# A change to a kernel

A Trainium2 kernel in raw Bass. Each change is traced through the code before it is run; then its result is given, and at the end why.

## The inputs

From the reference program:

~~~python
D_MODEL = 1024
BATCH = 1
SEQ = 512
DEPTH = 1
N_META = 16
CONV_WIDTH = 3
D_CONV = D_MODEL
CONV_GROUPS = 16
SB_HEAD_DIM = 64
SB_HEADS = 16
D_ATTN = SB_HEADS * SB_HEAD_DIM
N_BRANCH = 2
D_IN = 3 * D_CONV + 3 * D_ATTN + N_BRANCH * D_MODEL
D_FF = 2816
Q_BLOCK = 128
RMS_EPS = 1e-6
CHUNK = 64
SSM_WIDTH = 1024
SSM_GROUP = 16
SSM_GROUPS = SSM_WIDTH // SSM_GROUP
SSM_STATE = 64
DT_MIN = 1e-3
DT_MAX = 1e-1
MLA_HEADS = 16
QK_NOPE = 64
QK_ROPE = 32
V_HEAD = 64
Q_LORA = 256
KV_LORA = 256
MLA_WIDTH = MLA_HEADS * V_HEAD
ROPE_BASE = 10000.0
EPS = 1e-6
IN_SPLITS = (SSM_WIDTH, SSM_WIDTH, Q_LORA, KV_LORA, QK_ROPE, MLA_WIDTH, D_MODEL, D_MODEL)
IN_WIDTH = sum(IN_SPLITS)
_drawn_inputs = setup_inputs
def setup_inputs(seed=0):
    out = dict(first_inputs(seed))
    for name, value in second_inputs(seed + 1).items():
        if name != "x":
            out[name + "_2"] = value
    return out
def setup_inputs(seed=0):
    import zlib
    import numpy as np
    out = dict(_drawn_inputs(seed))
    spreads = {}
    factors = {'b_gate': 8.0,
     'b_ada_2': 6.686,
     'g_pre_2': 8.0,
     'ssm_log_dt_2': 34.12,
     'ssm_a_re_2': 64.0,
     'ssm_a_im_2': 24.296,
     'ssm_b_re_2': 36.664,
     'ssm_b_im_2': 37.4,
     'ssm_c_re_2': 35.4,
     'ssm_c_im_2': 37.784,
     'b_glu_2': 62.835,
     'g_q_norm_2': 8.0,
     'g_kv_norm_2': 8.0,
     'g_post_2': 50.31}
    for name, (base, spread) in spreads.items():
        noise = np.random.default_rng([zlib.crc32(name.encode()), seed]).standard_normal(out[name].shape)
        drawn = base * np.exp(spread * noise) if base else spread * noise
        out[name] = __import__('jax').numpy.asarray(drawn.astype(out[name].dtype))
    for name, factor in factors.items():
        out[name] = (out[name] * factor).astype(out[name].dtype)
    return out
~~~

## The kernel

This version passes the check below. Parts that the changes do not touch are left out, as marked.

~~~python
from contextlib import ExitStack
import concourse.bass as bass
from concourse import mybir
import numpy as np
F32 = mybir.dt.float32
F32R = mybir.dt.float32r
I32 = mybir.dt.int32
ALU = mybir.AluOpType
ACT = mybir.ActivationFunctionType
AX = mybir.AxisListType
P = 128
D = 1024
DT = D // P
META = 16
SEQ = 512
# ... lines 16 to 21 left out
FF = 2816
FT = FF // P
# ... lines 24 to 32 left out
N_U = N_END1
# ... lines 34 to 49 left out
T_DOWN = T_UP + 2 * FT
T_U = T_DOWN + DT
T_SSM = T_U + DT
# ... lines 53 to 66 left out
GROUPS, GP, NS = 64, 16, 64
SUB = 8
NC = SEQ // SUB
PAIRS = GROUPS // 2
PT_ = PAIRS // DT
GT = GROUPS // DT
LATT = 256 // P
# ... lines 74 to 104 left out
def as_lin(x):
    return x if isinstance(x, Lin) else Lin(x)
def val(x):
    return as_lin(x).value
# ... lines 109 to 113 left out
def nth(turn):
    return (as_lin(turn) // 2).value
# ... lines 116 to 125 stand in the diff
    for j in range(unroll):
        body(Lin(j))
    if steps > unroll:
        with eng.Fori(1, steps // unroll) as i:
            for j in range(unroll):
                body(Lin(j, unroll, i))
def halves(ap):
    return ap.rearrange("p (h t) -> p h t", h=2)
def build(nc, weights, cond, params, tokens, bmat, cmat, positions, out):
    ctx = ExitStack()
    with ctx:
        def sem(name):
            return ctx.enter_context(nc.semaphore(name))
# ... lines 139 to 141 left out
        UNIT = DT * L1 * 4
# ... lines 143 to 145 left out
        U = [40960 + UNIT * k for k in range(9)]
# ... lines 147 to 164 left out
        QS = [sb("QS0", [P, L1], A1, F32R), sb("QS1", [P, L1], A1 + 2112, F32R)]
# ... lines 166 to 181 left out
        IDENT = sb("IDENT", [P, P], M2)
# ... lines 183 to 189 left out
        NP = params.shape[1]
        PRM = sb("PRM", [P, NP], M2 + 3360)
# ... lines 192 to 200 left out
        V = [40960 + 16384 * k for k in range(9)]
# ... lines 202 to 204 left out
        X2H, X2L = tile2("X2H", 0), tile2("X2L", 1)
# ... lines 206 to 228 left out
        def places(start, end):
            at = [start]
            def place(name, shape, dt=F32):
                size = 4 * int(np.prod(shape[1:]))
                t = sb(name, shape, at[0], dt)
                at[0] += -(-size // 32) * 32
                assert at[0] <= end, name
                return t
            return place, at
        place, at5 = places(V[5], V[6])
        UT = place("UT", [P, 2, SUB, NC])
        tk0 = place("TK0", [P, GT, P])
        BT = place("BT", [P, 2, PT_ * P])
        BPR = place("BPR", [P, PT_, SUB, GP])
        BPI = place("BPI", [P, PT_, SUB, GP])
        TK = [tk0, sb("TK1", [P, GT, P], V[5])]
        tables_at = U[3] + 2 * FT * SEQ * 4
        assert tables_at + 4 * PAIRS * (4 * 8 + SUB + 1) == M1
        place, _ = places(tables_at, M1)
# ... lines 248 to 251 left out
        PWI = place("PWI", [P, PAIRS, SUB + 1])
        place, _ = places(M3 + 160 + 2048, 212800)
        PWR = place("PWR", [P, PAIRS, SUB + 1])
        MAG, COS, SIN, FR, FI = (place(f"PAR{i}", [P, PAIRS]) for i in range(5))
# ... lines 256 to 261 stand in the diff
        TU2 = place("TU2", [P, PAIRS])
        TUW = place("TUW", [P, 2, 4 * PAIRS])
        place, _ = places(U[1], U[2])
        CM = place("CM", [P, 2, PAIRS, GP])
        NCI = place("NCI", [P, PAIRS, GP])
        K1 = place("K1", [P, PT_, SUB + 1, GP])
        K2 = place("K2", [P, PT_, SUB + 1, GP])
        CQR = place("CQR", [P, PT_, SUB + 1, GP])
        CQI = place("CQI", [P, PT_, SUB + 1, GP])
# ... lines 271 to 288 stand in the diff
        VR = place("VR", [P, PT_, NC])
# ... lines 290 to 293 left out
        SR = [place(f"SR{k}", [P, PT_, NC + 1]) for k in range(2)]
        SI = [place(f"SI{k}", [P, PT_, NC + 1]) for k in range(2)]
        place, at8 = places(V[2], V[3])
        LQH = place("LQH", [P, LATT * S2], F32R)
        LQL = place("LQL", [P, LATT * S2], F32R)
        LKH = place("LKH", [P, LATT * S2], F32R)
        LKL = place("LKL", [P, LATT * S2], F32R)
        place, at9 = places(V[5], V[6])
# ... lines 302 to 306 left out
        place, at10 = places(V[8], M2)
        TAB = place("TAB", [P, S2])
        RO = place("RO", [P, S2])
# ... lines 310 to 321 left out
        mod_dram = nc.dram_tensor("mod_dram", (2, 24 * P), F32).ap()
# ... lines 323 to 328 stand in the diff
        Z = nc.alloc_psum_tensor("Z", [P, 1536], F32)
# ... lines 330 to 332 left out
        JV = [halves(j[:])[:, :, 0:HALF] for j in J]
# ... lines 334 to 338 left out
        (a_bada, a_gpre2, a_gpost2, a_glat, a_bglu, a_are, a_aim, a_ldt, a_d, a_inv, a_sgn) = (PARAM[k] for k in (
            "b_ada", "g_pre_2", "g_post_2", "g_lat", "b_glu", "a_re", "a_im", "log_dt", "ssm_d", "inv_freq", "sign"))
# ... lines 341 to 347 left out
        read_out = [sem(f"read_out{s}") for s in range(2)]
# ... lines 349 to 359 left out
        xl_ready = sem("xl_ready")
        t_ready = sem("t_ready")
        h_ready = sem("h_ready")
# ... lines 363 to 398 left out
        mat_landed = sem("mat_landed")
# ... lines 400 to 406 left out
        ut_copied = sem("ut_copied")
        u_stored = [sem(f"u_stored{k}") for k in range(2)]
# ... lines 409 to 412 left out
        cq_ready = sem("cq_ready")
# ... lines 414 to 421 stand in the diff
        g_done = sem("g_done")
# ... lines 423 to 426 left out
        tk_zeroed = sem("tk_zeroed")
# ... lines 428 to 477 left out
        def _(sp):
            sp.dma_start(PRM[:], params).then_inc(in_landed, 16)
# ... lines 480 to 515 left out
            for m in range(DT):
                load_one(N_OUT + 2 + 2 * m)
                load_one(N_OUT + 3 + 2 * m)
# ... lines 519 to 524 stand in the diff
            store_mod(2 * D + 4 * P, 4 * P, DT + 2)
# ... lines 526 to 528 left out
            stream(N_UP + 8, N_U)
            for m in range(3):
# ... lines 531 to 545 stand in the diff
            def load_us(half):
                for k in range(2):
                    sp.wait_ge(u_stored[k], val(16 * (2 * half + 2)))
                g = slice(half * GROUPS // 2, (half + 1) * GROUPS // 2)
                src = u_dram.rearrange("(g p) j c -> j p g c", p=GP)
                for j in range(SUB):
                    sp.dma_start(US[j * GP:(j + 1) * GP, g], src[j][:, g]).then_inc(us_landed[half], 16)
            for m in range(3, DT):
# ... lines 554 to 571 stand in the diff
                if positive(m - 1):
                    sp.wait_ge(y_done, val(m - 1))
                sp.wait_ge(tk_zeroed, m % 2 + 1)
# ... lines 575 to 592 stand in the diff
            def store_gate(m):
# ... lines 594 to 636 left out
        def _(pe):
# ... lines 638 to 814 left out
            def up(i):
                first = i.reg is None and i.base == 0
                job(N_UP + 2 * i, T_UP + 2 * i, XH, XL, xl_ready if first else None, DT, start=LIVE, half=HALFK)
                real(N_UP + 2 * i + 1, T_UP + 2 * i + 1)
# ... lines 819 to 846 left out
            def job2(n, t, xh, xl, ready=None, before=0):
                n, t = as_lin(n), as_lin(t)
                s, o = n % SPLIT, J[t % 2]
                pe.wait_ge(read_out[slot(t)], nth(t))
                pe.wait_ge(w_lo, val(n + 1))
                for k in range(8):
                    w = slice(k * P, (k + 1) * P)
                    if ready is not None:
                        pe.wait_ge(ready, before + k + 1)
                    for i, (ws, xs) in enumerate(((WH, xh), (WH, xl), (WL, xh))):
                        mm = pe.matmul(o[:, 0:S2], ws[:, s, w], xs[:, k * S2:(k + 1) * S2],
                                       start=(k == 0 and i == 0), stop=(k == 7 and i == 2))
                mm.then_inc(job_done, 1)
# ... lines 860 to 877 stand in the diff
                mm.then_inc(bt_turned, 1)
                pe.wait_ge(read_out[slot(t + 1)], nth(t + 1))
# ... lines 880 to 885 stand in the diff
                        at = 512 * (g % 2) + P * (g // 2)
                        mm = pe.matmul(J[(t + 1) % 2][0:GP, at:at + P], bb[r, PT_ * m + pr],
# ... lines 888 to 901 left out
            def turn_y(m):
# ... lines 903 to 905 left out
                for i in range(SUB):
                    for x in range(2):
                        r = half_rows(x)
# ... lines 909 to 919 stand in the diff
                if positive(m):
# ... lines 921 to 948 left out
            pe.wait_ge(xl_ready, 3 * DT + LATT)
            def attend(m):
# ... lines 951 to 965 left out
                def up(j, turn, xh, xl):
                    pe.wait_ge(read_out[slot(turn)], nth(turn))
                    for k in range(LATT):
                        w = slice((LATT * j + k) * P, (LATT * j + k + 1) * P)
                        for i, (ws, xs) in enumerate(((WH, xh), (WH, xl), (WL, xh))):
                            mm = pe.matmul(J[turn % 2][:, 0:S2], ws[:, s, w], xs[:, k * S2:(k + 1) * S2],
                                           start=(k == 0 and i == 0), stop=(k == LATT - 1 and i == 2))
                    return mm
                pe.wait_ge(w_lo, val(n + 1))
                up(0, t, LQH, LQL).then_inc(up_done, 1)
                up(1, t + 1, LQH, LQL).then_inc(up_done, 1)
# ... lines 977 to 1063 left out
        def _(act):
            def split_hi(n):
                n = as_lin(n)
                if n.base >= N_LAST:
                    return
                act.wait_ge(w_landed[n % RAW], val(16 * (n // RAW) + 16))
                if positive(n - SPLIT + 1):
                    act.wait_ge(job_done, val(n - SPLIT + 1))
                act.activation(WH[:, n % SPLIT, :], WR[:, n % RAW, :], ACT.Copy).then_inc(w_hi, 1)
# ... lines 1073 to 1226 left out
            for m in range(DT):
# ... lines 1228 to 1233 left out
                if m == 0:
                    act.activation(DTT[:], PRM[:, a_ldt:a_ldt + PAIRS], ACT.Exp).then_inc(trig_out, 1)
# ... lines 1236 to 1241 left out
            def pre_norm_hi(q, e, count):
                for m in range(DT):
                    act.wait_ge(h_ready, val(count * DT + m + 1))
# ... lines 1245 to 1248 left out
                    act.activation(XH[:, m * L1 + LIVE:(m + 1) * L1], [CT, VT][m % 2][:, 0:KEPT], ACT.Copy)\
                       .then_inc(xh_ready, 1)
# ... lines 1251 to 1256 stand in the diff
                if positive(3 * i):
                    act.wait_ge(fconv_step, val(3 * i))
                act.activation(halves(PP[:, 0:KEPT]), JK[as_lin(t) % 2], ACT.Copy).then_inc(read_out[t % 2], 1)
                split_hi(n + 4)
                act.wait_ge(fconv_step, val(3 * i + 3))
                if i.base or i.reg is not None:
                    act.wait_ge(read_out[slot(t - 1)], nth(t - 1) + 1)
# ... lines 1264 to 1270 stand in the diff
                while n < down_slots_after(m):
                    split_hi(n)
                    n += 1
                if m % 4 == 3:
                    act.wait_ge(job_done, val(N_DOWN + FT * (m + 1) // 8))
# ... lines 1276 to 1284 left out
            def result2(n, t):
                act.wait_ge(job_done, val(as_lin(n) + 1))
                return J[as_lin(t) % 2][:, 0:S2]
            for m in range(DT):
                act.wait_ge(h_ready, val(DT + m + 1))
                square2(Q_PRE2 + m, H[:, m * L1 + META:(m + 1) * L1])
            root(4, S2)
            for m in range(DT):
# ... lines 1293 to 1305 stand in the diff
                if positive(m):
                    act.wait_ge(b_done, val(m))
                act.activation(BT[:].rearrange("p x n -> p (x n)"), J[t % 2][:], ACT.Copy)\
                   .then_inc(read_out[t % 2], 1)
                act.wait_ge(g_done, val(m + 1))
                if positive(16 * SUB * m):
                    act.wait_ge(tk_landed, val(16 * SUB * m))
# ... lines 1313 to 1318 stand in the diff
                               ZT[:].rearrange("p (i c) -> p i c", i=SUB), ACT.Copy)\
                   .then_inc(yg_ready, 1)
            for m in range(DT):
# ... lines 1322 to 1329 stand in the diff
                    kernel_out(m + 1)
# ... lines 1331 to 1335 left out
            for k in range(4):
# ... lines 1337 to 1342 left out
                if k == 2:
                    act.wait_ge(trig_in, 2)
                    act.activation(TAB[:], TAB[:], ACT.Sin, scale=PRM[:, a_sgn:a_sgn + 1]).then_inc(trig_out, 1)
# ... lines 1346 to 1351 left out
            for k in range(4):
# ... lines 1353 to 1357 left out
                dst = (LQH, LKH)[k // LATT]
# ... lines 1359 to 1466 left out
        def _(dve):
            def split_lo(n):
                n = as_lin(n)
                if n.base >= N_LAST:
                    return
                dve.wait_ge(w_hi, val(n + 2))
                dve.tensor_tensor(WL[:, n % SPLIT, :], WR[:, n % RAW, :], WH[:, n % SPLIT, :].bitcast(F32),
                                  ALU.subtract).then_inc(w_lo, 1)
# ... lines 1475 to 1510 left out
            def q_lo(m, t):
                dve.wait_ge(qk_hi, val(2 * m + 1))
                for x in range(2):
                    r, other = slice(64 * x, 64 * x + 64), slice(64 - 64 * x, P - 64 * x)
                    ins = dve.scalar_tensor_tensor(out=halves(QS[x][other]), in0=JV[as_lin(t) % 2][r], scalar=0.125,
# ... lines 1516 to 1657 left out
            def link(ins):
                steps[0] += 1
                ins.then_inc(setup, 1)
                dve.wait_ge(setup, steps[0])
            def mul(o, x, y):
                link(dve.tensor_tensor(o, x, y, ALU.mult))
            def add(o, x, y, op=ALU.add):
                link(dve.tensor_tensor(o, x, y, op))
            def cmul(o_r, o_i, a_r, a_i, b_r, b_i, t1, t2):
                mul(t1, a_r, b_r)
                mul(t2, a_i, b_i)
                add(o_r, t1, t2, ALU.subtract)
                mul(t1, a_r, b_i)
                mul(t2, a_i, b_r)
                add(o_i, t1, t2)
# ... lines 1673 to 1679 left out
            def parameters(part):
                if part == 0:
# ... lines 1682 to 1685 left out
                    dve.nop().then_inc(trig_in, 1)
                if part == 2:
# ... lines 1688 to 1690 left out
                    mul(ABR[:], MAG[:], COS[:])
                    mul(ABI[:], MAG[:], SIN[:])
                    mul(PT1[:], are, are)
                    mul(PT2[:], aim, aim)
# ... lines 1695 to 1701 stand in the diff
                    mul(FR[:], FR[:], DEN[:])
                    mul(PT1[:], ABI[:], are)
                    mul(PT2[:], NUM[:], aim)
                    add(FI[:], PT1[:], PT2[:], ALU.subtract)
                    mul(FI[:], FI[:], DEN[:])
                    link(dve.memset(PWR[:, :, 0:1], 1.0))
# ... lines 1708 to 1722 stand in the diff
                split_lo(n + 4)
                dve.wait_ge(sq_done, val(Q_MIX + m + 1))
                dve.nop().then_inc(read_out[t % 2], 1)
# ... lines 1726 to 1731 left out
            def add_normed(f, stride, g, r, count, start):
                for m in range(DT):
                    s = slice(m * L1 + start, (m + 1) * L1)
                    tmp = [CT, VT][m % 2][:, 0:L1 - start]
                    if m >= 2:
                        dve.wait_ge(h_ready, val(count * DT + m - 1))
                    dve.scalar_tensor_tensor(out=tmp, in0=f[:, (m + 1) * stride - (L1 - start):(m + 1) * stride],
                                             scalar=PRM[:, g + m:g + m + 1], in1=r,
                                             op0=ALU.mult, op1=ALU.mult).then_inc(t_ready, 1)
                    dve.wait_ge(t_ready, val(count * DT + m + 1))
                    dve.tensor_tensor(H[:, s], H[:, s], tmp, ALU.add).then_inc(h_ready, 1)
# ... lines 1743 to 1746 left out
            dve.wait_ge(h_ready, DT)
            normed(H, g_pref, 2, r, 1, LIVE)
            def up(i):
                n, t = N_UP + 2 * i, T_UP + 2 * i
                split_lo(n + 3)
                dve.wait_ge(read_out[slot(t)], nth(t) + 1)
                if positive(i):
                    dve.wait_ge(gelu_done, val(i))
                taps(i, cw_ffn, FT, fconv_step, SEQ, META - LIVE)
                split_lo(n + 4)
                dve.wait_ge(job_done, val(n + 2))
                dve.wait_ge(gelu_done, val(i + 1))
                if positive(i):
                    dve.wait_ge(f_lo, val(i))
                dve.tensor_tensor(CT[:, 0:SEQ], J[(t + 1) % 2][:, 0:SEQ], VT[:, 0:SEQ], ALU.mult)\
                   .then_inc(read_out[(t + 1) % 2], 1)
                dve.wait_ge(f_hi, val(i + 1))
                low(FL[:, cols(i * SEQ, SEQ)], CT[:, 0:SEQ], FH[:, cols(i * SEQ, SEQ)]).then_inc(f_lo, 1)
            repeat(dve, FT, 2, up)
            n = N_DOWN + SPLIT - 1
            for m in range(DT):
# ... lines 1768 to 1770 left out
                if m == 0:
                    dve.wait_ge(cm_landed, 16)
                    dve.tensor_scalar(NCI[:], CM[:, 1], -1.0, None, ALU.mult).then_inc(nci_ready, 1)
                dve.wait_ge(sq_done, val(Q_FFN + m + 1))
                dve.nop().then_inc(read_out[(T_DOWN + m) % 2], 1)
# ... lines 1776 to 1778 left out
            dve.wait_ge(job_done, N_U)
# ... lines 1780 to 1785 left out
            def root2(e, last, count):
                dve.wait_ge(sq_summed, val(last))
                r = RB[:, e % 2, 0:S2]
                dve.tensor_scalar(r, Z[:, 0:S2], 1.0 / count, EPS, ALU.mult, ALU.add).then_inc(r_step, 1)
# ... lines 1790 to 1793 left out
            dve.wait_ge(h_ready, 2 * DT)
            r = root2(4, Q_PRE2 + DT, D)
            def low2(m):
                dve.wait_ge(xh_ready, val(2 * DT + m + 1))
                s = slice(m * S2, (m + 1) * S2)
                dve.scalar_tensor_tensor(out=X2L[:, s], in0=[CT, VT][m % 2][:, 0:S2], scalar=MB[:, m:m + 1],
                                         in1=X2H[:, s].bitcast(F32), op0=ALU.add, op1=ALU.subtract).then_inc(xl_ready, 1)
            for x in range(2):
                dve.wait_ge(cq_stored[x], 16 * DT)
            for m in range(DT):
                if m >= 2:
                    dve.wait_ge(xl_ready, val(2 * DT + m - 1))
                dve.scalar_tensor_tensor(out=[CT, VT][m % 2][:, 0:S2], in0=H[:, m * L1 + META:(m + 1) * L1],
                                         scalar=GG[:, m:m + 1], in1=r, op0=ALU.mult, op1=ALU.mult).then_inc(xf_ready, 1)
                if m:
                    low2(m - 1)
# ... lines 1810 to 1846 stand in the diff
                        link(dve.memset(SI[k][:, :, 0:1], 0.0))
                    for x in range(2):
                        r, w = slice(64 * x, 64 * x + 64), [64, GROUPS, GP]
# ... lines 1850 to 1860 stand in the diff
                cmul(WC[:], WS[:], WAR_[:, ps].unsqueeze(3).to_broadcast(w4), WAI[:, ps].unsqueeze(3).to_broadcast(w4),
                     WBR[:, ps].unsqueeze(2).to_broadcast(w4), WBI[:, ps].unsqueeze(2).to_broadcast(w4),
                     VR[:].rearrange("p a (b c) -> p a b c", b=8), VI[:].rearrange("p a (b c) -> p a b c", b=8))
                link(dve.tensor_copy(MT[:], MAG[:, ps].unsqueeze(2).to_broadcast([P, PT_, NC])))
                link(dve.memset(MT[:, :, 0:1], 0.0))
                wc, ws = (x[:].rearrange("p a b c -> p a (b c)") for x in (WC, WS))
                dve.wait_ge(b_done, val(m + 1))
                br, bi = (Z[:, 512 * (m % 2) + PT_ * NC * x:512 * (m % 2) + PT_ * NC * (x + 1)]
                          .rearrange("p (a c) -> p a c", a=PT_) for x in range(2))
                mul(V1[:], br, wc)
                mul(V2[:], bi, ws)
                add(VR[:], V1[:], V2[:])
                mul(V1[:], bi, wc)
                mul(V2[:], br, ws)
                add(VI[:], V1[:], V2[:], ALU.subtract)
                flat = [x[:].rearrange("p a c -> p (a c)") for x in (MT, VR, VI, V1, V2)]
                link(dve.tensor_tensor_scan(flat[3], flat[0], flat[1], 0.0, ALU.mult, ALU.add))
                link(dve.tensor_tensor_scan(flat[4], flat[0], flat[2], 0.0, ALU.mult, ALU.add))
                if positive(m - 1):
                    dve.wait_ge(y_done, val(m - 1))
                mul(VR[:], V1[:], wc)
                mul(VI[:], V2[:], ws)
                add(SR[m % 2][:, :, 1:], VR[:], VI[:], ALU.subtract)
                mul(VR[:], V1[:], ws)
# ... lines 1885 to 1894 stand in the diff
                split_lo(N_LAT + 3 + k)
                dve.wait_ge(sq_done, val(Q_LAT + k + 1))
                dve.nop().then_inc(read_out[(T_LAT + k) % 2], 1)
                if k == 1:
# ... lines 1899 to 1902 left out
                    dve.nop().then_inc(trig_in, 1)
            def low_lat(k):
                dve.wait_ge(xh_ready, val(3 * DT + k + 1))
                s = slice(k % LATT * S2, (k % LATT + 1) * S2)
                low((LQL, LKL)[k // LATT][:, s], [CT, VT][k % 2][:, 0:S2], (LQH, LKH)[k // LATT][:, s]).then_inc(xl_ready, 1)
            def latent(first, r):
                for k in range(first, first + LATT):
                    if k >= 2:
                        dve.wait_ge(xl_ready, val(3 * DT + k - 1))
                    dve.scalar_tensor_tensor(out=[CT, VT][k % 2][:, 0:S2], in0=LATF[:, k * S2:(k + 1) * S2],
                                             scalar=PRM[:, a_glat + k:a_glat + k + 1], in1=r,
                                             op0=ALU.mult, op1=ALU.mult).then_inc(xf_ready, 1)
# ... lines 1915 to 1925 left out
            dve.nop().then_inc(read_out[(T_LAT + 4) % 2], 1)
# ... lines 1927 to 1930 left out
            for x in range(2):
                ins = low(K2L[x][64:96], RO[0:32], K2H[x][64:96])
            ins.then_inc(kr_ready, 1)
            dve.wait_ge(kr_ready, 1)
            def attend(m):
# ... lines 1936 to 1941 left out
                dve.nop().then_inc(read_out[t % 2], 1)
                dve.tensor_tensor(RO[0:64], RO[0:64], R2[0:64], ALU.add).then_inc(rope_ready, 1)
                dve.wait_ge(rope_hi, val(h + 4))
                for x in range(2):
                    ins = low(Q2L[x][64:96], RO[32 * x:32 * x + 32], Q2H[x][64:96])
                ins.then_inc(q_ready, 1)
                dve.wait_ge(q_top, val(h + 2))
                for x in range(2):
                    ins = low(Q2L[x][0:64], J[(t + 1) % 2][64 * x:64 * x + 64, 0:S2], Q2H[x][0:64])
                ins.then_inc(read_out[(t + 1) % 2], 1)
                dve.wait_ge(k_hi, val(m + 1))
                for x in range(2):
                    ins = low(K2L[x][0:64], J[t % 2][64 * x:64 * x + 64, 0:S2], K2H[x][0:64])
# ... lines 1955 to 2057 left out
        def _(pool):
# ... lines 2059 to 2089 left out
            def link(ins):
                steps[0] += 1
                ins.then_inc(pool_step, 1)
                pool.wait_ge(pool_step, steps[0])
            def tt(o, x, y, op=ALU.mult):
                return pool.tensor_tensor(o, x, y, op)
            gather_squares(Q_MIX, SA1, KEPT)
            pool.wait_ge(pow_ready, 1)
            pool.wait_ge(xl_ready, 2 * DT)
# ... lines 2099 to 2114 left out
            for number, (wr, wi) in ((3, (WBR, WBI)), (6, (WAR_, WAI))):
                link(pool.memset(wr[:, :, 0:1], 1.0))
                link(pool.memset(wi[:, :, 0:1], 0.0))
                for k in (1, 2, 4):
# ... lines 2119 to 2121 left out
                    turned(wr[:, :, k:2 * k], wi[:, :, k:2 * k],
                           ur.unsqueeze(2).to_broadcast(w), ui.unsqueeze(2).to_broadcast(w),
                           wr[:, :, 0:k], wi[:, :, 0:k], t1_, t2_)
                    if number < 8:
# ... lines 2126 to 2131 stand in the diff
            pool.wait_ge(nci_ready, 1)
            def outputs(m):
                ps = slice(PT_ * m, PT_ * (m + 1))
                w = [P, PT_, SUB + 1, GP]
# ... lines 2136 to 2139 left out
                if m:
                    pool.wait_ge(cq_stored[0], 16 * m)
                tt(CQR[:], K1[:], K2[:], ALU.add).then_inc(cq_ready, 1)
                pool.wait_ge(cq_ready, 2 * m + 1)
                pool.dma_start(cp_dram[m, 0], CQR[:].rearrange("p a i q -> p (a i q)")).then_inc(cq_stored[0], 16)
                link(tt(K1[:], nci, pr))
                link(tt(K2[:], cr, pi))
                if m:
                    pool.wait_ge(cq_stored[1], 16 * m)
                tt(CQI[:], K1[:], K2[:], ALU.subtract).then_inc(cq_ready, 1)
                pool.wait_ge(cq_ready, 2 * m + 2)
                pool.dma_start(cp_dram[m, 1], CQI[:].rearrange("p a i q -> p (a i q)")).then_inc(cq_stored[1], 16)
            outputs(0)
            for m in range(1, DT):
# ... lines 2154 to 2163 stand in the diff
            for x in range(2):
                v = PAT[:, x].rearrange("p (i h t) -> p i h t", i=4, h=2)[:, :, x]
# ... lines 2166 to 2170 left out
            pool.nop().then_inc(pattern, 1)
# ... lines 2172 to 2187 left out
def kernel(**inputs):
# ... lines 2189 to 2216 left out
    up = np.concatenate([blocks(wr), blocks(wq), blocks(wk), blocks(wv)], axis=1)
# ... lines 2218 to 2246 left out
    def states(x):
        return x.reshape(PAIRS, P, GP).transpose(1, 0, 2)
    bmat = np.stack([states(a["ssm_b_re_2"][0]), states(a["ssm_b_im_2"][0])], axis=1)
# ... lines 2250 to 2259 left out
~~~

## The check

Each version is built for the chip and then run in the instruction-level simulator with its race detector on. The run must end, and the outputs must be finite and agree with the reference within bounds. A version can fail by a data race, a semaphore race, a deadlock, NaN or inf, wrong values, a read of memory that it has not written, or a refusal by the build. The simulator fills memory that was never written with NaN and refuses most reads of bytes that still belong to an earlier tile.

## Change 1, to the kernel above

~~~diff
--- before.py
+++ after.py
@@ -116,10 +116,12 @@
 def t_gate(m, j):
     m = as_lin(m)
     return T_GATE + (-1, 0, 1, 3)[j] if m.reg is None and m.base == 0 else T_GATE + 4 * m + j
+def t_u(m):
+    return T_U + m if m < DT - 1 else T_SSM + 1
 def t_zs(m):
-    return T_SSM + 2 + 3 * m if m else T_SSM
+    return T_SSM + 2 + 3 * m
 def t_turned(m):
-    return T_SSM + 3 * m if m else T_SSM + 1
+    return T_SSM + 3 * m if m else T_SSM - 1
 def cols(start, size):
     return bass.ds(as_lin(start).value, size)
 def repeat(eng, steps, unroll, body):
@@ -256,6 +258,17 @@
         place, _ = places(U[4], U[5])
         DTT, LRDT, THETA, TURNS, SINH, ABR, ABI, DEN, PT1, PT2, NUM = (place(f"SM{i}", [P, PAIRS]) for i in range(11))
         TS = place("TS", [P, 2, 4 * PAIRS])
+        BM = place("BM", [P, 2, PAIRS, GP])
+        C1 = place("C1", [P, PAIRS, GP])
+        C2 = place("C2", [P, PAIRS, GP])
+        BQ = [place(f"BQ{x}", [P, PAIRS, GP]) for x in range(2)]
+        place, _ = places(U[5], U[3] + FT * SEQ * 4)
+        RVR = place("RVR", [P, PAIRS, SUB])
+        RVI = place("RVI", [P, PAIRS, SUB])
+        BQR = [place(f"BQR{k}", [P, PT_, SUB, GP]) for k in range(2)]
+        BQI = [place(f"BQI{k}", [P, PT_, SUB, GP]) for k in range(2)]
+        BQ_ALIVE = (U[4] - U[3]) // (SEQ * 4)
+        assert BQ_ALIVE == 8
         place, _ = places(M1 + 8480, M1 + 8480 + 4 * L1)
         TURN = [place(f"TURN{i}", [P, PAIRS]) for i in range(4)]
         TU1 = place("TU1", [P, PAIRS])
@@ -271,18 +284,13 @@
         place, at6 = places(V[6], tables_at)
         BBR = place("BBR", [P, PAIRS, GP])
         BBI = place("BBI", [P, PAIRS, GP])
-        BM = place("BM", [P, 2, PAIRS, GP])
-        C1 = place("C1", [P, PAIRS, GP])
-        C2 = place("C2", [P, PAIRS, GP])
-        RVR = place("RVR", [P, PAIRS, SUB])
-        RVI = place("RVI", [P, PAIRS, SUB])
         YT = place("YT", [P, SUB, PT_, GP])
         DD = place("DD", [P, GROUPS, GP])
         CPR = [place(f"CPR{k}", [P, PT_, SUB + 1, GP]) for k in range(2)]
         CPI = [place(f"CPI{k}", [P, PT_, SUB + 1, GP]) for k in range(2)]
         GS = place("GS", [GP, GT * P])
-        BQR = [place(f"BQR{k}", [P, PT_, SUB, GP]) for k in range(2)]
-        BQI = [place(f"BQI{k}", [P, PT_, SUB, GP]) for k in range(2)]
+        BPR = [BPR, place("BPR1", [P, PT_, SUB, GP])]
+        BPI = [BPI, place("BPI1", [P, PT_, SUB, GP])]
         place, at7 = places(M1, M2)
         WC = place("WC", [P, PT_, 8, 8])
         WS = place("WS", [P, PT_, 8, 8])
@@ -323,6 +331,7 @@
         u_dram = nc.dram_tensor("u_dram", (D, SUB, NC), F32).ap()
         res_dram = nc.dram_tensor("res_dram", (P, DT, S2), F32).ap()
         cp_dram = nc.dram_tensor("cp_dram", (DT, 2, P, PT_ * (SUB + 1) * GP), F32).ap()
+        bb_dram = nc.dram_tensor("bb_dram", (2, P, PAIRS * GP), F32).ap()
         bp_dram = nc.dram_tensor("bp_dram", (DT, 2, P, PT_ * SUB * GP), F32).ap()
         gate_dram = nc.dram_tensor("gate_dram", (DT, P, S2), F32).ap()
         J = [nc.alloc_psum_tensor(f"J{s}", [P, 1024], F32) for s in range(2)]
@@ -414,8 +423,11 @@
         cq_stored = [sem(f"cq_stored{x}") for x in range(2)]
         cp_landed = [sem(f"cp_landed{k}") for k in range(2)]
         bq_ready = sem("bq_ready")
+        bb_made = sem("bb_made")
+        bb_stored = sem("bb_stored")
+        bb_landed = sem("bb_landed")
         bq_stored = [sem(f"bq_stored{k}") for k in range(2)]
-        bp_landed = sem("bp_landed")
+        bp_landed = [sem(f"bp_landed{k}") for k in range(2)]
         dd_ready = sem("dd_ready")
         pow_ready = sem("pow_ready")
         bt_turned = sem("bt_turned")
@@ -519,6 +531,8 @@
                 if m == 0:
                     sp.wait_ge(job_done, N_OUT)
                 sp.dma_start(H[:, m * L1:(m + 1) * L1], x_view[:, m]).then_inc(h_landed, 16)
+                if m == 0:
+                    sp.dma_start(BM[:], bmat).then_inc(mat_landed, 16)
                 if m == 5:
                     store_mod(2 * D, 4 * P, DT + 1)
             load_weights(N_UP + 2)
@@ -531,15 +545,12 @@
                 load_one(N_U + m)
             sp.wait_ge(h_ready, 2 * DT)
             sp.dma_start(res_dram, H[:].rearrange("p (m t) -> p m t", m=DT)[:, :, META:]).then_inc(res_saved, 16)
-            sp.dma_start(BM[:], bmat).then_inc(mat_landed, 16)
             def load_cp(m):
                 for x, dst in enumerate((CPR[m % 2], CPI[m % 2])):
                     sp.dma_start(dst[:].rearrange("p a i q -> p (a i q)"), cp_dram[m, x]).then_inc(cp_landed[m % 2], 16)
             def load_bp(m):
-                sp.wait_ge(bq_stored[m % 2], 32 * ((m + 1) // 2))
-                sp.wait_ge(bt_turned, m)
-                for x, dst in enumerate((BPR, BPI)):
-                    sp.dma_start(dst[:].rearrange("p a j q -> p (a j q)"), bp_dram[m, x]).then_inc(bp_landed, 16)
+                for x, dst in enumerate((BPR[m % 2], BPI[m % 2])):
+                    sp.dma_start(dst[:].rearrange("p a j q -> p (a j q)"), bp_dram[m, x]).then_inc(bp_landed[m % 2], 16)
             def store_u(m):
                 sp.wait_ge(ut_copied, val(m + 1))
                 sp.dma_start(u_dram[m * P:(m + 1) * P], UT[:, m % 2]).then_inc(u_stored[m % 2], 16)
@@ -554,18 +565,24 @@
                 load_one(N_U + m)
                 if m >= 4:
                     store_u(m - 4)
-            for x in range(2):
-                sp.wait_ge(cq_stored[x], 16 * DT)
-            for m in range(2):
-                load_cp(m)
+                if m == 4:
+                    sp.wait_ge(bb_stored, 32)
+                    for x, dst in enumerate((BBR, BBI)):
+                        sp.dma_start(dst[:].rearrange("p a q -> p (a q)"), bb_dram[x]).then_inc(bb_landed, 16)
+                if m in (5, 6):
+                    sp.wait_ge(bq_stored[0], 16 * DT)
+                    sp.wait_ge(bq_stored[1], 16 * DT)
+                    sp.wait_ge(cq_stored[0], 16 * DT)
+                    sp.wait_ge(cq_stored[1], 16 * DT)
+                    load_bp(m - 5)
+                    load_cp(m - 5)
             sp.wait_ge(res_saved, 16)
             sp.wait_ge(xl_ready, 3 * DT)
             for k in range(4):
                 load_one(N_SSM + k)
-                store_u(4 + k)
                 if k == 0:
                     load_us(0)
-            load_us(1)
+                store_u(4 + k)
             def load_kernel(m):
                 t = t_turned(m) + 1
                 sp.wait_ge(read_out[slot(t)], nth(t) + 1)
@@ -575,18 +592,20 @@
                 src = GS[:].rearrange("p (g n) -> p g n", g=GT)
                 for j in range(SUB):
                     sp.dma_start(TK[m % 2][j * GP:(j + 1) * GP, :, j * GP:], src[:, :, 0:P - j * GP]).then_inc(tk_landed, 16)
-            load_bp(1)
             load_kernel(0)
             for m in range(DT):
                 if N_SSM + 4 + m < N_ATT:
                     load_one(N_SSM + 4 + m)
+                if m + 2 < DT:
+                    sp.wait_ge(bt_turned, m + 1)
+                    load_bp(m + 2)
                 if m >= 1 and m + 1 < DT:
                     sp.wait_ge(y_done, m)
                     load_cp(m + 1)
-                if m + 2 < DT:
-                    load_bp(m + 2)
                 if m + 1 < DT:
                     load_kernel(m + 1)
+                if m == 1:
+                    load_us(1)
             for n in range(N_SSM + 4 + DT, N_ATT):
                 load_one(n)
             sp.dma_start(POSI[:], positions.partition_broadcast(P)).then_inc(pos_landed, 16)
@@ -860,18 +879,15 @@
             pe.wait_ge(r_step, 2 * 3 + 2)
             for m in range(DT):
                 sum_squares2(Q_PRE2 + m, m == 0, m == DT - 1)
-            for m in range(DT):
-                job2(N_U + m, T_U + m, X2H, X2L, xl_ready if m == 0 else None, 2 * DT)
+            for m in range(DT - 1):
+                job2(N_U + m, t_u(m), X2H, X2L, xl_ready if m == 0 else None, 2 * DT)
             def half_rows(x):
                 return slice(64 * x, 64 * x + 64)
             def states_in(m):
                 t = t_turned(m)
                 pe.wait_ge(read_out[slot(t)], nth(t))
-                if m == 0:
-                    pe.wait_ge(bq_ready, 1)
-                else:
-                    pe.wait_ge(bp_landed, 32 * m)
-                for x, b in enumerate((BPR, BPI)):
+                pe.wait_ge(bp_landed[m % 2], 32 * (m // 2 + 1))
+                for x, b in enumerate((BPR[m % 2], BPI[m % 2])):
                     for pr in range(PT_):
                         mm = pe.transpose(J[t % 2][:, 512 * x + P * pr:512 * x + P * (pr + 1)],
                                           b[:, pr].rearrange("p j q -> p (j q)"), IDENT[:])
@@ -880,6 +896,7 @@
                 pe.wait_ge(cp_landed[m % 2], 32 * (m // 2 + 1))
                 if m == 0:
                     pe.wait_ge(dd_ready, 2)
+                    pe.wait_ge(bb_landed, 32)
                 for g in range(GT):
                     pr, r = g // 2, half_rows(g % 2)
                     for x, (bb, cp) in enumerate(((BBR, CPR[m % 2]), (BBI, CPI[m % 2]))):
@@ -909,11 +926,11 @@
                         mm = pe.matmul(ZT[r, NC * i:NC * (i + 1)], YT[r, i].rearrange("p a q -> p (a q)"), IDENT[r, r],
                                        start=True, stop=True, skip_group_check=True)
                 mm.then_inc(yt_turned, 1)
+            states_in(0)
+            job2(N_U + DT - 1, t_u(DT - 1), X2H, X2L)
             for m in range(DT):
                 job2(N_SSM + m, t_zs(m), X2H, X2L)
-                if m == 0:
-                    states_in(0)
-                else:
+                if m:
                     turn_y(m - 1)
                 if m + 1 < DT:
                     states_in(m + 1)
@@ -1251,6 +1268,7 @@
             root(1, KEPT)
             pre_norm_hi(Q_PREF, 2, 0)
             def up(i):
+                i = as_lin(i)
                 n, t = N_UP + 2 * i, T_UP + 2 * i
                 split_hi(n + 3)
                 act.wait_ge(job_done, val(as_lin(n) + 1))
@@ -1264,7 +1282,12 @@
                 act.activation(VT[:, 0:SEQ], CV[:, 0:SEQ], ACT.Gelu_apprx_tanh).then_inc(gelu_done, 1)
                 act.wait_ge(read_out[slot(t + 1)], nth(t + 1) + 1)
                 act.activation(FH[:, cols(i * SEQ, SEQ)], CT[:, 0:SEQ], ACT.Copy).then_inc(f_hi, 1)
-            repeat(act, FT, 2, up)
+            repeat(act, BQ_ALIVE, 2, up)
+            act.wait_ge(bq_ready, DT)
+            for k in range(2):
+                act.wait_ge(bq_stored[k], 16 * DT)
+            act.wait_ge(bb_stored, 32)
+            repeat(act, FT - BQ_ALIVE, 2, lambda i: up(i + BQ_ALIVE))
             n = N_DOWN + SPLIT - 1
             for m in range(DT):
                 t = T_DOWN + m
@@ -1293,13 +1316,6 @@
                 act.wait_ge(xf_ready, val(2 * DT + m + 1))
                 act.activation(X2H[:, m * S2:(m + 1) * S2], [CT, VT][m % 2][:, 0:S2], ACT.Identity,
                                bias=MB[:, m:m + 1]).then_inc(xh_ready, 1)
-            for m in range(DT):
-                split_hi(N_U + 3 + m)
-                src = result2(N_U + m, T_U + m)
-                if m >= 2:
-                    act.wait_ge(u_stored[m % 2], val(16 * (m // 2)))
-                act.activation(UT[:, m % 2], src.rearrange("p (c j) -> p j c", j=SUB), ACT.Copy)\
-                   .then_inc(ut_copied, 1)
             def kernel_out(m):
                 t = t_turned(m)
                 act.wait_ge(bt_turned, val(m + 1))
@@ -1313,6 +1329,15 @@
                 act.activation(GS[:].rearrange("p (r x n) -> p x r n", x=2, n=P),
                                J[(t + 1) % 2][0:GP, :].rearrange("p (x r n) -> p x r n", x=2, n=P), ACT.Copy)\
                    .then_inc(read_out[(t + 1) % 2], 1)
+            for m in range(DT):
+                if m == DT - 1:
+                    kernel_out(0)
+                split_hi(N_U + 3 + m)
+                src = result2(N_U + m, t_u(m))
+                if m >= 2:
+                    act.wait_ge(u_stored[m % 2], val(16 * (m // 2)))
+                act.activation(UT[:, m % 2], src.rearrange("p (c j) -> p j c", j=SUB), ACT.Copy)\
+                   .then_inc(ut_copied, 1)
             def y_back(m):
                 act.wait_ge(yt_turned, m + 1)
                 act.activation(YG[:, m * S2:(m + 1) * S2].rearrange("p (c i) -> p i c", i=SUB),
@@ -1322,8 +1347,6 @@
                 split_hi(N_SSM + m + 3)
                 src = result2(N_SSM + m, t_zs(m))
                 act.activation(SZS[:, m * S2:(m + 1) * S2], src, ACT.Silu).then_inc(read_out[t_zs(m) % 2], 1)
-                if m == 0:
-                    kernel_out(0)
                 if m:
                     y_back(m - 1)
                 if m + 1 < DT:
@@ -1695,7 +1718,7 @@
                     add(DEN[:], PT1[:], PT2[:])
                     link(dve.reciprocal(DEN[:], DEN[:]))
                     link(dve.tensor_scalar(NUM[:], ABR[:], 1.0, None, ALU.subtract))
-                if part == 4:
+                if part == 3:
                     mul(PT1[:], NUM[:], are)
                     mul(PT2[:], ABI[:], aim)
                     add(FR[:], PT1[:], PT2[:])
@@ -1708,15 +1731,24 @@
                     link(dve.memset(PWI[:, :, 0:1], 0.0))
                     link(dve.tensor_copy(PWR[:, :, 1], ABR[:]))
                     link(dve.tensor_copy(PWI[:, :, 1], ABI[:]))
-                if part in (5, 6):
-                    for k in ((1, 2), (4,))[part - 5]:
+                if part in (4, 5):
+                    for k in ((1, 2), (4,))[part - 4]:
                         w = [P, PAIRS, k]
                         t1_, t2_ = (TS[:, x, 0:PAIRS * k].rearrange("p (a b) -> p a b", b=k) for x in range(2))
                         cmul(PWR[:, :, k + 1:2 * k + 1], PWI[:, :, k + 1:2 * k + 1],
                              PWR[:, :, k:k + 1].to_broadcast(w), PWI[:, :, k:k + 1].to_broadcast(w),
                              PWR[:, :, 1:k + 1], PWI[:, :, 1:k + 1], t1_, t2_)
-                    if part == 6:
-                        dve.nop().then_inc(pow_ready, 1)
+                if part == 6:
+                    dve.wait_ge(mat_landed, 16)
+                    wide = [P, PAIRS, GP]
+                    frb, fib = FR[:].unsqueeze(2).to_broadcast(wide), FI[:].unsqueeze(2).to_broadcast(wide)
+                    cmul(BQ[0][:], BQ[1][:], frb, fib, BM[:, 0], BM[:, 1], C1[:], C2[:])
+                    dve.nop().then_inc(bb_made, 1)
+                if part == 7:
+                    for j in range(SUB):
+                        dve.tensor_copy(RVR[:, :, j], PWR[:, :, SUB - 1 - j])
+                        ins = dve.tensor_copy(RVI[:, :, j], PWI[:, :, SUB - 1 - j])
+                    ins.then_inc(pow_ready, 1)
             for m in range(DT):
                 n, t = N_OUT + 2 * m, T_OUT + m
                 split_lo(n + 3)
@@ -1810,37 +1842,11 @@
             low2(DT - 1)
             split_lo(N_U + 3)
             split_lo(N_U + 4)
-            def inputs(m):
-                ps = slice(PT_ * m, PT_ * (m + 1))
-                w = [P, PT_, SUB, GP]
-                rr, ri = (x[:, ps].unsqueeze(3).to_broadcast(w) for x in (RVR, RVI))
-                bbr, bbi = (x[:, ps].unsqueeze(2).to_broadcast(w) for x in (BBR, BBI))
-                k1, k2 = (x[:].rearrange("p (a j) q -> p a j q", a=PT_) for x in (C1, C2))
-                o_r, o_i = (BQR[m % 2], BQI[m % 2]) if m else (BPR, BPI)
-                if m >= 3:
-                    dve.wait_ge(bq_stored[m % 2], 32 * ((m - 1) // 2))
-                mul(k1, bbr, rr)
-                mul(k2, bbi, ri)
-                add(o_r[:], k1, k2, ALU.subtract)
-                mul(k1, bbr, ri)
-                mul(k2, bbi, rr)
-                dve.tensor_tensor(o_i[:], k1, k2, ALU.add).then_inc(bq_ready, 1)
-                dve.wait_ge(bq_ready, m + 1)
             for m in range(DT):
                 if m >= 2:
                     split_lo(N_U + 3 + m)
                 dve.wait_ge(ut_copied, val(m + 1))
-                dve.nop().then_inc(read_out[(T_U + m) % 2], 1)
-                if m == 0:
-                    dve.wait_ge(mat_landed, 16)
-                    wide = [P, PAIRS, GP]
-                    frb, fib = FR[:].unsqueeze(2).to_broadcast(wide), FI[:].unsqueeze(2).to_broadcast(wide)
-                    cmul(BBR[:], BBI[:], frb, fib, BM[:, 0], BM[:, 1], C1[:], C2[:])
-                    for j in range(SUB):
-                        dve.tensor_copy(RVR[:, :, j], PWR[:, :, SUB - 1 - j])
-                        link(dve.tensor_copy(RVI[:, :, j], PWI[:, :, SUB - 1 - j]))
-                if m:
-                    inputs(m - 1)
+                dve.nop().then_inc(read_out[t_u(m) % 2], 1)
                 if m == 1:
                     for k in range(2):
                         link(dve.memset(SR[k][:, :, 0:1], 0.0))
@@ -1850,11 +1856,6 @@
                         dve.tensor_tensor(DD[r], IDENT[r, 64 * x:64 * x + GP].unsqueeze(1).to_broadcast(w),
                                           PRM[r, a_d:a_d + GROUPS].unsqueeze(2).to_broadcast(w),
                                           ALU.mult).then_inc(dd_ready, 1)
-                    dve.memset(TK[0][:], 0.0).then_inc(tk_zeroed, 1)
-            inputs(DT - 1)
-            for k in range(2):
-                dve.wait_ge(u_stored[k], 16 * DT // 2)
-            dve.memset(TK[1][:], 0.0).then_inc(tk_zeroed, 1)
             def states(m):
                 ps = slice(PT_ * m, PT_ * (m + 1))
                 w4 = [P, PT_, 8, 8]
@@ -1885,10 +1886,10 @@
                 mul(VI[:], V2[:], wc)
                 dve.tensor_tensor(SI[m % 2][:, :, 1:], VR[:], VI[:], ALU.add).then_inc(s_ready, 1)
                 dve.wait_ge(s_ready, m + 1)
+                if m == DT - 2:
+                    states(0)
             for m in range(DT):
                 split_lo(N_SSM + m + 3)
-                if m == 0:
-                    states(0)
                 if m + 1 < DT:
                     states(m + 1)
             for k in range(4):
@@ -2126,6 +2127,29 @@
                         square_turn(number)
                     number += 1
             pool.nop().then_inc(tables_ready, 1)
+            pool.wait_ge(bb_made, 1)
+            for x in range(2):
+                pool.dma_start(bb_dram[x], BQ[x][:].rearrange("p a q -> p (a q)")).then_inc(bb_stored, 16)
+            def inputs(m):
+                ps = slice(PT_ * m, PT_ * (m + 1))
+                w = [P, PT_, SUB, GP]
+                rr, ri = (x[:, ps].unsqueeze(3).to_broadcast(w) for x in (RVR, RVI))
+                bbr, bbi = (x[:, ps].unsqueeze(2).to_broadcast(w) for x in BQ)
+                k1, k2 = (x[:].rearrange("p (a j) q -> p a j q", a=PT_) for x in (C1, C2))
+                if m >= 2:
+                    for k in range(2):
+                        pool.wait_ge(bq_stored[k], 16 * (m - 1))
+                link(tt(k1, bbr, rr))
+                link(tt(k2, bbi, ri))
+                link(tt(BQR[m % 2][:], k1, k2, ALU.subtract))
+                pool.dma_start(bp_dram[m, 0], BQR[m % 2][:].rearrange("p a j q -> p (a j q)")).then_inc(bq_stored[0], 16)
+                link(tt(k1, bbr, ri))
+                link(tt(k2, bbi, rr))
+                tt(BQI[m % 2][:], k1, k2, ALU.add).then_inc(bq_ready, 1)
+                pool.wait_ge(bq_ready, m + 1)
+                pool.dma_start(bp_dram[m, 1], BQI[m % 2][:].rearrange("p a j q -> p (a j q)")).then_inc(bq_stored[1], 16)
+            for m in range(DT):
+                inputs(m)
             pool.wait_ge(job_done, N_DOWN)
             pool.dma_start(CM[:], cmat).then_inc(cm_landed, 16)
             pool.wait_ge(cm_landed, 16)
@@ -2154,10 +2178,11 @@
                 outputs(m)
                 if m < DT - 1:
                     gather_one(Q_FFN, m, SA1, SEQ)
-            for m in range(1, DT):
-                pool.wait_ge(bq_ready, m + 1)
-                for x, src in enumerate((BQR[m % 2], BQI[m % 2])):
-                    pool.dma_start(bp_dram[m, x], src[:].rearrange("p a j q -> p (a j q)")).then_inc(bq_stored[m % 2], 16)
+            pool.wait_ge(h_ready, 2 * DT)
+            pool.memset(TK[0][:], 0.0).then_inc(tk_zeroed, 1)
+            for k in range(2):
+                pool.wait_ge(u_stored[k], 16 * DT // 2)
+            pool.memset(TK[1][:], 0.0).then_inc(tk_zeroed, 1)
             pool.wait_ge(yt_turned, DT)
             pool.memset(PAT[:], 0.0).then_inc(pattern, 1)
             pool.wait_ge(pattern, 1)
~~~

### Trace

1. The hunks, in the diff's order.
 - Turns: new `t_u`; `t_zs(0)` becomes T_SSM+2 and `t_turned(0)` becomes T_SSM-1.
 - SBUF: BM, C1, C2 and BQ go to U[4]; RVR, RVI, BQR and BQI go to U[5]; BPR and BPI become pairs.
 - New `bb_dram`. New semaphores `bb_made`, `bb_stored`, `bb_landed`; `bp_landed` becomes a pair.
 - SP: BM is loaded earlier; the first `load_bp` and `load_cp` calls now stand in the U loop, which also gains the BBR/BBI loads; `load_us` is reordered.
 - PE: `states_in(0)` runs before the last U job and waits on `bp_landed[m % 2]` and `bb_landed`.
 - ACT: the `up` loop is split at BQ_ALIVE; `kernel_out(0)` moves into the U loop at m = 7.
 - DVE: parameter parts are renumbered, with new parts 6 and 7; `inputs` and the TK memsets are removed; the call to `states(0)` moves.
 - Pool: gains the BQ stores, `inputs` and the TK memsets.

2. Turns. Do two jobs share a J slot out of order? U jobs 0..6 use T_U..T_U+6. `states_in(0)` uses T_U+7 and T_SSM, U job 7 uses T_SSM+1, `t_zs(0)` is T_SSM+2, `t_turned(1)` is T_SSM+3 (with +4), and `t_zs(1)` is T_SSM+5. PE issues them in that order, and each turn number appears once. On the odd slot, DVE releases T_U+5, ACT releases T_U+7 in `kernel_out(0)`, and DVE releases T_SSM+1. PE waits on `read_out` before each reuse, so these increments are ordered.

3. Space, in bytes. U[4] holds 11*128 + 1024 + 4096 + 2048 + 2048 + 4096 = 14720. With L1 = 528 (QS1 starts 2112 bytes after QS0), UNIT is 16896, so this fits. From U[5] = 125440 to U[3] + 45056 = 136704 there are 11264 bytes. RVR and RVI take 2048 and the four BQ tiles take 8192, which is 10240 in all. The assert gives 16896 // 2048 = 8, which holds.

4. Can the FFN result overwrite these tiles early? F tiles 0..7 end at U[3]+16384, below U[4] = U[3]+16896. Tile 8 is the first to reach U[4]. Before it ACT waits for `bq_ready` DT, both `bq_stored` at 128 and `bb_stored` 32. DVE writes FL only after `f_hi`, so it follows the same gate. The second F buffer starts at 136704, past the tiles. What held U[4] and U[5] during the out-projection stands in left-out lines.

5. Who writes the new operands before Pool reads them? Part 6 waits `mat_landed` 16, runs a fully linked `cmul` into BQ, then increments `bb_made`. Part 7 fills RVR and RVI, and its last copy increments `pow_ready`; the VectorE queue is FIFO. Pool waits for both. All operands are SBUF, which Pool may access. The calls of `parameters` are left out, so the call with part 7 cannot be confirmed.

6. Pool `inputs`, by hand. m=0 issues a store on `bq_stored[0]` and one on `bq_stored[1]`; m=1 issues one more on each. At m=2, `pool.wait_ge(bq_stored[k], 16 * (m - 1))` waits for 16 on each, so as to reuse BQR[0] and BQI[0]. Is that count met only by the m=0 store? No: no completion wait on store 0 precedes the issue of store 1. The Trainium skill's DMA page says that two DMAs in flight on one semaphore can fill each other's count, and that one queue does not order their completion. The removed code used `bq_stored[m % 2]`, one semaphore per slot. Each wait from m=2 to m=7 is thus open to mixed increments. Several Pool operations separate the stores, so an actual early pass is unlikely on a typical timing, but nothing orders it.

7. SP. `load_bp(0)` at m=5 needs `bq_stored` and `cq_stored` at 128; Pool's work for those does not depend on the U jobs in the printed lines. `load_us(0)` needs `u_stored` at 32 on each parity, which stores 0..3 supply before it. `load_us(1)` needs 64, after `store_u(7)`. `load_bp(m + 2)` waits `bt_turned` m+1, so its BPR slot has been read; at most one load per slot semaphore is outstanding. These close.

8. TK memsets. TK[1] overlays UT at V[5]; 2*8*64*4 = 4096 equals 8*128*4. Pool waits for both `u_stored` at 64 before that memset. `load_kernel(0)` needs only `tk_zeroed` 1, and the first memset follows `h_ready` 2*DT. No cycle appears here.

9. DVE `states`. Where does `states(0)` now run? The added lines `if m == DT - 2:` / `states(0)` follow `dve.wait_ge(s_ready, m + 1)` at the same indentation. That wait belongs to the body of `def states(m)`, whose header stands as context after the U loop. The added test is therefore inside `states` itself, not in the U loop. The old `if m == 0: states(0)` in the N_SSM loop is removed, and no other printed call of `states(0)` exists.

10. The DVE loop by hand. At m=0, `split_lo(N_SSM + 3)` runs and then `states(1)`. It first waits `b_done` 2. If PE supplies that, it goes on and writes SR[1] and SI[1]. Its final operation increments `s_ready` from 0 to 1, then `dve.wait_ge(s_ready, m + 1)` asks for 2. The increment in `states` is the only printed one, one per call, and the next call lies behind this wait. In the old order `states(0)` gave 1 and `states(1)` gave 2, so one increment per call matches the passing code and leaves no spare from another engine.

11. Could the new inner call rescue it? It fires only when m is 6, and only after that instance's own wait for 7. Calls 1 to 5 must finish first, and the first of them never does. If `b_done` 2 were itself held back by consumers of state 0, DVE would stop earlier in the same call; the result is the same.

12. Consequence. With DVE stopped, `split_lo(N_SSM + 4)` never runs, so `w_lo` stops and PE's `job2` for that job can never run. ACT and SP then wait in turn. DVE's self-wait holds on every schedule.

13. Ranking. The `states` order is a certain self-wait: DVE needs `s_ready` 2 with one increment made. The shared `bq_stored` count of step 6 lies earlier in time and is a real semaphore hazard, which the race detector may report first; whether it treats two stores of the Pool queue as ordered is not shown. The other traced places close, apart from the left-out lines named. The forecast is a hang in the SSM phase, with a semaphore race as the main alternative.

Verdict before the run: it deadlocks (chance of passing: 2 in 100).

### Result

The version failed with a semaphore race.

~~~text
SemaphoreRace: Pool (I-12086) waits for semaphore $185 bq_stored0 >= 16, which can be met by Pool (I-12063) (incremented it to 16) and also by Pool (I-12077) (incremented it to 32): on hardware the wait may pass after either.
~~~

## Trying a fix

Step 6 found this: `$185` is `bq_stored0`, whose 16 can come from store 0 (I-12063) or store 1 (I-12077). A repair must give each buffer its own semaphore. Step 9's nested `states(0)` call is a second fault; it goes back ahead of `states(1)`.

~~~diff
--- before.py
+++ after.py
@@ -1887,8 +1887,8 @@
                 dve.tensor_tensor(SI[m % 2][:, :, 1:], VR[:], VI[:], ALU.add).then_inc(s_ready, 1)
                 dve.wait_ge(s_ready, m + 1)
-                if m == DT - 2:
+            for m in range(DT):
+                split_lo(N_SSM + m + 3)
+                if m == 0:
                     states(0)
-            for m in range(DT):
-                split_lo(N_SSM + m + 3)
                 if m + 1 < DT:
                     states(m + 1)
@@ -2138,15 +2138,14 @@
                 k1, k2 = (x[:].rearrange("p (a j) q -> p a j q", a=PT_) for x in (C1, C2))
                 if m >= 2:
-                    for k in range(2):
-                        pool.wait_ge(bq_stored[k], 16 * (m - 1))
+                    pool.wait_ge(bq_stored[m % 2], 32 * (m // 2))
                 link(tt(k1, bbr, rr))
                 link(tt(k2, bbi, ri))
                 link(tt(BQR[m % 2][:], k1, k2, ALU.subtract))
-                pool.dma_start(bp_dram[m, 0], BQR[m % 2][:].rearrange("p a j q -> p (a j q)")).then_inc(bq_stored[0], 16)
+                pool.dma_start(bp_dram[m, 0], BQR[m % 2][:].rearrange("p a j q -> p (a j q)")).then_inc(bq_stored[m % 2], 16)
                 link(tt(k1, bbr, ri))
                 link(tt(k2, bbi, rr))
                 tt(BQI[m % 2][:], k1, k2, ALU.add).then_inc(bq_ready, 1)
                 pool.wait_ge(bq_ready, m + 1)
-                pool.dma_start(bp_dram[m, 1], BQI[m % 2][:].rearrange("p a j q -> p (a j q)")).then_inc(bq_stored[1], 16)
+                pool.dma_start(bp_dram[m, 1], BQI[m % 2][:].rearrange("p a j q -> p (a j q)")).then_inc(bq_stored[m % 2], 16)
             for m in range(DT):
                 inputs(m)
~~~

Each slot receives both stores of its turn, so the wait for 32 * (m // 2) counts every store issued on it so far, and the next ones follow the wait. Four turns of 32 give 128, which the ACT and SP waits already ask for. With `states(0)` first, `s_ready` reaches 1 and then 2. The remaining risk is a race over the moved tiles in U[4] and U[5], whose earlier users stand in left-out lines. Chance of passing: 72 in 100.

The patched version passed the check.

The run confirms that the patched version passes as a whole; it was not run on a chip. The `bq_stored` hunks cure the reported race and add no wait. A semaphore for each buffer is one repair and not, as the text before the patch says, the only one: with the semaphores of the change, a wait for `16 * m` on each would count every store issued so far, but it would also wait for the stores of turn m - 1. No run tested a hunk alone, so the hang behind the nested `states(0)` is not proven by a run. The patch gives up that call's new place and restores the old one in the N_SSM loop. The printed lines show no further place to mend.

## Why change 1 failed

The rule is in the Trainium skill's DMA page: two DMAs in flight on one semaphore can fill each other's count, because their engines finish independently. Before the change, `bq_stored[m % 2]` counted both stores of one slot, and each wait asked for their full sum before the slot was reused.

A chip can be harmed: an engine still reading `BQR[0]` for the m = 0 store may meet the m = 2 overwrite. Not run.

The trace in hindsight. Step 6 found the cause with the right numbers; step 13 went wrong by ranking it below the hang: "whether it treats two stores of the Pool queue as ordered is not shown". The DMA page, cited in step 6, already says that one queue does not order completion, and the check lists a semaphore race as a failure of its own. Step 6's "unlikely on a typical timing" therefore carried no weight. The time order was printed too: ACT waits for `bq_ready` DT inside the FFN, before any `states` call, so Pool's m = 2 wait runs well before the hang.

The self-wait of steps 9 to 11 follows from the printed indentation, but the failing run stopped earlier, and the patched version mends both places at once, so no run shows the hang.

Step 2's "odd slot" is odd only as an offset from T_U, whose parity is not printed.

To carry over. For each wait for at least a count, look for increments of that semaphore that the wait does not count. Such an increment is safe when it is ordered after the wait, or after the increments that the wait counted; it races when it is ordered after neither and the wait can be met by it in place of an increment that the wait counts. Such a race fails the check even if timing favours it, and it ranks ahead of a hang that the run would reach only later.
